# A change to a kernel

A Trainium2 kernel in Tile for eight cores. Each change is traced through the code before it is run; then its result is given, and at the end why.

## The reference

~~~python
import jax, jax.numpy as jnp
from jax import lax
import numpy as np
D_MODEL = 1024
BATCH = 1
SEQ = 256
DEPTH = 4
N_MIXERS = 3
N_A = (DEPTH + 2) // 3
N_B = (DEPTH + 1) // 3
N_C = DEPTH // 3
D_RNN = 1280
A_HEADS = 16
A_HEAD_DIM = D_RNN // A_HEADS
A_CONV = 4
LRU_C = 8.0
D_SGU = D_MODEL
SGU_CHUNK = 128
SGU_GROUPS = 8
SGU_GROUP_DIM = D_SGU // SGU_GROUPS
D_CONV = D_MODEL
C_CONV = 3
D_FF = 4 * D_MODEL
EPS = 1e-6
kernel_name = "hybrid_rglru_sgu_shortconv_trunk"
def _rmsnorm(x, g):
    x32 = x.astype(jnp.float32)
    y = x32 * lax.rsqrt(jnp.mean(x32 * x32, axis=-1, keepdims=True) + EPS)
    return y.astype(x.dtype) * g
def _causal_dwconv(x, w):
    k = w.shape[0]
    return lax.conv_general_dilated(
        x, w[:, None, :].astype(x.dtype), window_strides=(1,),
        padding=[(k - 1, 0)], dimension_numbers=("NWC", "WIO", "NWC"),
        feature_group_count=x.shape[-1])
def _lru_combine(left, right):
    a_l, b_l = left
    a_r, b_r = right
    return a_l * a_r, a_r * b_l + b_r
def _rglru_mixer(h, w_in, conv_w, conv_b, gate_a_w, gate_a_b, gate_x_w, gate_x_b, lam, w_out):
    b, s, _ = h.shape
    gate, xr = jnp.split(h @ w_in, 2, axis=-1)
    gate = jax.nn.gelu(gate)
    xr = _causal_dwconv(xr, conv_w) + conv_b
    xh = xr.reshape(b, s, A_HEADS, A_HEAD_DIM)
    r = jax.nn.sigmoid(jnp.einsum("bshi,hij->bshj", xh, gate_a_w).reshape(b, s, D_RNN) + gate_a_b)
    ig = jax.nn.sigmoid(jnp.einsum("bshi,hij->bshj", xh, gate_x_w).reshape(b, s, D_RNN) + gate_x_b)
    log_a = -LRU_C * r.astype(jnp.float32) * jax.nn.softplus(-lam.astype(jnp.float32))
    a = jnp.exp(log_a)
    u = jnp.sqrt(-jnp.expm1(2.0 * log_a)) * (ig * xr).astype(jnp.float32)
    _, hs = lax.associative_scan(_lru_combine, (a, u), axis=1)
    return (hs.astype(h.dtype) * gate) @ w_out
def _sgu_mixer(h, w_in, norm_g, w_s, s_bias, w_out):
    b, s, _ = h.shape
    z = jax.nn.gelu(h @ w_in)
    u, v = jnp.split(z, 2, axis=-1)
    v = _rmsnorm(v, norm_g)
    n_chunks = s // SGU_CHUNK
    v = v.reshape(b, n_chunks, SGU_CHUNK, SGU_GROUPS, SGU_GROUP_DIM)
    causal = jnp.tril(jnp.ones((SGU_CHUNK, SGU_CHUNK), dtype=bool))
    w_causal = jnp.where(causal[None], w_s, jnp.zeros((), w_s.dtype))
    mixed = jnp.einsum("gts,bnsgc->bntgc", w_causal, v) + s_bias.T[None, None, :, :, None]
    y = u * mixed.reshape(b, s, D_SGU)
    return y @ w_out
def _shortconv_mixer(h, w_in, conv_w, w_out):
    gb, gc, xv = jnp.split(h @ w_in, 3, axis=-1)
    y = gb * _causal_dwconv(gc * xv, conv_w)
    return y @ w_out
def _sqrelu_mlp(h, w1, w2):
    return jnp.square(jax.nn.relu(h @ w1)) @ w2
def setup_float32(seed: int = 0) -> dict:
    key = jax.random.key(0)
    ks = jax.random.split(key, 24)
    f32 = jnp.float32
    def w(k, shape, fan_in):
        return jax.random.normal(k, shape, f32) * (fan_in ** -0.5)
    def gain(k, shape):
        return 1.0 + 0.1 * jax.random.normal(k, shape, f32)
    def bias(k, shape, scale=0.1):
        return scale * jax.random.normal(k, shape, f32)
    a_c = jax.random.uniform(ks[11], (N_A, D_RNN), f32, minval=0.9, maxval=0.999)
    a0 = a_c ** (1.0 / LRU_C)
    a_lambda = jnp.log(a0) - jnp.log1p(-a0)
    return {
        "x": jax.random.normal(ks[0], (BATCH, SEQ, D_MODEL), f32),
        "norm_mix_g": gain(ks[1], (DEPTH, D_MODEL)),
        "norm_mlp_g": gain(ks[2], (DEPTH, D_MODEL)),
        "final_norm_g": gain(ks[3], (D_MODEL,)),
        "a_w_in": w(ks[4], (N_A, D_MODEL, 2 * D_RNN), D_MODEL),
        "a_conv_w": w(ks[5], (N_A, A_CONV, D_RNN), A_CONV),
        "a_conv_b": bias(ks[6], (N_A, D_RNN)),
        "a_gate_a_w": w(ks[7], (N_A, A_HEADS, A_HEAD_DIM, A_HEAD_DIM), A_HEAD_DIM),
        "a_gate_a_b": bias(ks[8], (N_A, D_RNN)),
        "a_gate_x_w": w(ks[9], (N_A, A_HEADS, A_HEAD_DIM, A_HEAD_DIM), A_HEAD_DIM),
        "a_gate_x_b": bias(ks[10], (N_A, D_RNN)),
        "a_lambda": a_lambda,
        "a_w_out": w(ks[12], (N_A, D_RNN, D_MODEL), D_RNN),
        "b_w_in": w(ks[13], (N_B, D_MODEL, 2 * D_SGU), D_MODEL),
        "b_norm_g": gain(ks[14], (N_B, D_SGU)),
        "b_w_s": w(ks[15], (N_B, SGU_GROUPS, SGU_CHUNK, SGU_CHUNK), SGU_CHUNK),
        "b_s_bias": gain(ks[16], (N_B, SGU_GROUPS, SGU_CHUNK)),
        "b_w_out": w(ks[17], (N_B, D_SGU, D_MODEL), D_SGU),
        "c_w_in": w(ks[18], (N_C, D_MODEL, 3 * D_CONV), D_MODEL),
        "c_conv_w": w(ks[19], (N_C, C_CONV, D_CONV), C_CONV),
        "c_w_out": w(ks[20], (N_C, D_CONV, D_MODEL), D_CONV),
        "mlp_w1": w(ks[21], (DEPTH, D_MODEL, D_FF), D_MODEL),
        "mlp_w2": w(ks[22], (DEPTH, D_FF, D_MODEL), D_FF),
    }
def reference_float32(x, norm_mix_g, norm_mlp_g, final_norm_g,
              a_w_in, a_conv_w, a_conv_b, a_gate_a_w, a_gate_a_b, a_gate_x_w, a_gate_x_b, a_lambda, a_w_out,
              b_w_in, b_norm_g, b_w_s, b_s_bias, b_w_out,
              c_w_in, c_conv_w, c_w_out,
              mlp_w1, mlp_w2):
    for i in range(DEPTH):
        kind, j = i % N_MIXERS, i // N_MIXERS
        h = _rmsnorm(x, norm_mix_g[i])
        if kind == 0:
            mix = _rglru_mixer(h, a_w_in[j], a_conv_w[j], a_conv_b[j], a_gate_a_w[j], a_gate_a_b[j],
                               a_gate_x_w[j], a_gate_x_b[j], a_lambda[j], a_w_out[j])
        elif kind == 1:
            mix = _sgu_mixer(h, b_w_in[j], b_norm_g[j], b_w_s[j], b_s_bias[j], b_w_out[j])
        else:
            mix = _shortconv_mixer(h, c_w_in[j], c_conv_w[j], c_w_out[j])
        x = x + mix
        x = x + _sqrelu_mlp(_rmsnorm(x, norm_mlp_g[i]), mlp_w1[i], mlp_w2[i])
    return _rmsnorm(x, final_norm_g)
_drawn_inputs = setup_float32
def setup_float32(seed=0):
    import zlib
    import numpy as np
    out = dict(_drawn_inputs(seed))
    spreads = {}
    factors = {'a_gate_a_b': 4.762}
    for name, (base, spread) in spreads.items():
        noise = np.random.default_rng([zlib.crc32(name.encode()), seed]).standard_normal(out[name].shape)
        drawn = base * np.exp(spread * noise) if base else spread * noise
        out[name] = __import__('jax').numpy.asarray(drawn.astype(out[name].dtype))
    for name, factor in factors.items():
        out[name] = (out[name] * factor).astype(out[name].dtype)
    return out
def setup_inputs():
    return {k: jnp.asarray(v).astype(jnp.bfloat16) for k, v in setup_float32(0).items()}
def reference(**inputs):
    out = reference_float32(**{k: v.astype(jnp.float32) for k, v in inputs.items()})
    return jax.tree.map(lambda v: v.astype(jnp.bfloat16), out)
~~~

## The kernel

This version passes the check below.

~~~python
import concourse.bass as bass
import concourse.tile as tile
from concourse import mybir
BF = mybir.dt.bfloat16
F32 = mybir.dt.float32
ALU = mybir.AluOpType
AF = mybir.ActivationFunctionType
GROUPS = [list(range(8))]
EPS = 1e-6
D = 1024
C0 = 0.7978845608028654
C1 = 0.044715 * C0
MESH = ("core_a", "core_b", "hbm")
def input_shard_spec():
    return {
        "a_conv_w": (None, None, MESH),
        "a_conv_b": (None, MESH),
        "a_gate_a_w": (None, MESH, None, None),
        "a_gate_a_b": (None, MESH),
        "a_gate_x_w": (None, MESH, None, None),
        "a_gate_x_b": (None, MESH),
        "a_lambda": (None, MESH),
        "a_w_out": (None, MESH, None),
        "b_norm_g": (None, MESH),
        "b_w_s": (None, MESH, None, None),
        "b_s_bias": (None, MESH, None),
        "b_w_out": (None, MESH, None),
        "c_conv_w": (None, None, MESH),
        "c_w_out": (None, MESH, None),
        "mlp_w1": (None, None, MESH),
        "mlp_w2": (None, MESH, None),
    }
class Trunk:
    def __init__(self, tc, ins, outs):
        self.tc, self.nc, self.ins, self.out = tc, tc.nc, ins, outs[0]
    def build(self, const, wts, work, xps, zps, ops):
        self.const, self.wts, self.work = const, wts, work
        self.xps, self.zps, self.ops = xps, zps, ops
        self.recv = [[const.tile([128, D], BF, name=f"recv{s}{h}") for h in range(2)] for s in range(4)] * 2
        self.gath = [[const.tile([128, 8, 128], BF, name=f"gath{s}{h}") for h in range(2)] for s in range(4)] * 2
        self.rbc = {s: [const.tile([128, 8, 16], F32, name=f"rbc{s}{h}") for h in range(2)] for s in (2, 4, 6)}
        self.vst = [const.tile([128, 8], F32, name=f"vst{h}") for h in range(2)]
        shared = [t[:] for row in self.recv[:4] + self.gath[:4] + list(self.rbc.values()) for t in row]
        shared += [t[:] for t in self.vst]
        n_sems = 16 + 16 + 6 + 2
        ET = mybir.EngineType
        order = [ET.PE, ET.DVE, ET.Activation, ET.Pool, ET.SP]
        with self.tc.collective(replica_groups=GROUPS, shared_outs=shared, sems=n_sems) as cc:
            self.cc, self.sem_i = cc, 0
            with self.tc.manual_schedule(engines=set(order)):
                self.start()
                self.run()
    def run(self):
        def adv(g, n=1):
            for _ in range(n):
                next(g, None)
        def mix(*turns):
            for g, n in zip(turns[::2], turns[1::2]):
                adv(g, n)
        def unit(g, prev):
            adv(g, 2)
            adv(prev, 2)
            adv(g)
            adv(prev)
            adv(g, 99)
        a0, a1 = [self.mixer_a(0, 0, h) for h in range(2)]
        adv(a0)
        self.first_rb(0)
        self.params_a()
        mix(a0, 2, a1, 1)
        self.first_rb(1)
        self.params_lam()
        mix(a0, 1, a1, 1, a0, 2, a1, 1)
        self.late_loads()
        adv(a1)
        self.late_gains()
        self.warm(8)
        mix(a0, 1, a1, 1, a0, 2, a1, 1, a0, 1, a1, 2, a0, 99)
        o = self.own(0, 0, "M")
        self.warm(5)
        mix(a1, 2, o, 2, a1, 99, o, 1)
        self.warm(2)
        o, m = self.own(0, 1, "M"), self.mlp(1, 0, 0)
        mix(m, 1, o, 2, m, 2, o, 1)
        self.late_constants()
        adv(m, 99)
        unit(self.mlp(1, 0, 1), self.own(1, 0, "B"))
        b0, b1 = [self.mixer_b(2, h) for h in range(2)]
        o = self.own(1, 1, "B")
        mix(b0, 2, o, 2)
        self.warm(4)
        mix(b0, 2, o, 1, b1, 1)
        self.late_diags()
        mix(b0, 1, b1, 1, b0, 1)
        self.warm(1)
        mix(b1, 2, b0, 99)
        o = self.own(2, 0, "M")
        self.warm(4)
        mix(b1, 1, o, 2, b1, 1)
        self.warm(2)
        mix(o, 1, b1, 99)
        unit(self.mlp(3, 1, 0), self.own(2, 1, "M"))
        unit(self.mlp(3, 1, 1), self.own(3, 0, "C"))
        unit(self.mixer_c(4, 0), self.own(3, 1, "C"))
        unit(self.mixer_c(4, 1), self.own(4, 0, "M"))
        unit(self.mlp(5, 2, 0), self.own(4, 1, "M"))
        unit(self.mlp(5, 2, 1), self.own(5, 0, "A"))
        a0, a1 = [self.mixer_a(6, 1, h) for h in range(2)]
        o = self.own(5, 1, "A")
        mix(a0, 3, o, 1, a0, 1, o, 2, a0, 2, a1, 2, a0, 1, a1, 2)
        self.warm(8)
        mix(a0, 2, a1, 1, a0, 1, a1, 3, a0, 99)
        self.warm(5)
        o = self.own(6, 0, "M")
        mix(a1, 2, o, 2, a1, 99, o, 1)
        self.warm(2)
        unit(self.mlp(7, 3, 0), self.own(6, 1, "M"))
        o = self.finish(0)
        unit(self.mlp(7, 3, 1), o)
        adv(o, 99)
        adv(self.finish(1), 99)
    def send(self, dst, src, **pat):
        cc = self.cc
        sem = cc.sems[self.sem_i]
        self.sem_i += 1
        inc = cc.remote_dma_broadcast_einops(dst, src, remote_sem=sem, **pat)
        cc.wait_inc(sem, inc, acquire=[dst])
    def slices(self, name, l, n, width, parts, step):
        t = self.wts.tile([128, 8, len(parts), width], BF, name=name + str(l))
        out = []
        for part in parts:
            src = self.ins[n][l][:, bass.ds(self.pid * width + part * step, width)].rearrange("(k p) c -> p k c", p=128)
            for k in range(0, 8, 4):
                out.append((t[:, k:k + 4, parts.index(part), :], src[:, k:k + 4, :]))
        return t, out
    def rows(self, name, src, n, p, cut=1):
        t = self.wts.tile([p, n, src.shape[-1]], BF, name=name)
        v = src.rearrange("(k p) c -> p k c", p=p)
        return t, [(t[:, k:k + cut, :], v[:, k:k + cut, :]) for k in range(0, n, cut)]
    def weights(self):
        ins = self.ins
        self.pid = self.nc.sync.partition_id()
        self.w_a_in, self.w_a_out, self.w1, self.w2 = [], [], [], []
        loads = {}
        for l in range(2):
            t, p = self.slices("wain", l, "a_w_in", 160, (1, 0), 1280)
            self.w_a_in.append(t)
            t, q = self.rows(f"waout{l}", ins["a_w_out"][l], 2, 80)
            self.w_a_out.append(t)
            loads["A%d" % l] = p + q
        for l in range(4):
            t, p = self.rows(f"w1{l}", ins["mlp_w1"][l], 8, 128)
            self.w1.append(t)
            t, q = self.rows(f"w2{l}", ins["mlp_w2"][l], 4, 128)
            self.w2.append(t)
            q = [(d[:, :, n * 512:n * 512 + 512], v[:, :, n * 512:n * 512 + 512]) for d, v in q for n in range(2)]
            loads["M%d" % l] = p + q
        self.w_b_in, p = self.slices("wbin", 0, "b_w_in", 128, (0, 1), 1024)
        self.w_b_out, q = self.rows("wbout", ins["b_w_out"][0], 1, 128)
        loads["B"] = p + q
        self.w_c_in, p = self.slices("wcin", 0, "c_w_in", 128, (1, 2, 0), 1024)
        self.w_c_out, q = self.rows("wcout", ins["c_w_out"][0], 1, 128)
        loads["C"] = p + q
        return loads
    def load(self, pieces):
        for dst, src in pieces:
            self.nc.sync.dma_start(out=dst, in_=src)
    def load_more(self, n):
        part, self.later = self.later[:n], self.later[n:]
        if part:
            d = part[0][0]
            self.nc.gpsimd.memset(d[0:1, 0:1] if len(d.shape) == 2 else d[0:1, 0:1, 0:1], 0.0)
            self.load(part)
    def start(self):
        nc, ins, C, work = self.nc, self.ins, self.const, self.work
        x = ins["x"][0]
        loads = self.weights()
        self.later = loads["M1"][8:] + loads["C"] + loads["M2"] + loads["A1"] + loads["M3"]
        nc.scalar.preload_act_table_set("natural_log_exp_and_others")
        x_in = []
        p1 = C.tile([32, 128], BF, name="par1")
        p2 = [C.tile([16, 80], BF, name="par2"), C.tile([8, 80], BF, name="par2b")]
        self.par8 = C.tile([80, 24], F32, name="par8T")
        self.dg = C.tile([80, 2, 8, 80], BF, name="dga")
        p3 = C.tile([44, 128], BF, name="par3")
        self.gw = C.tile([81, 2, 2, 2, 80], BF, name="gatew")
        for h in range(2):
            t = C.tile([128, D], BF, name=f"xin{h}")
            nc.scalar.dma_start(out=t[:], in_=x[h * 128:(h + 1) * 128, :])
            x_in.append(t)
            if h == 0:
                nc.scalar.dma_start(out=p1[:], in_=ins["norm_mix_g"].rearrange("l (b p) -> (l b) p", p=128))
        self.load(loads["A0"][0:2])
        x_own = C.tile([16, 2, D], BF, name="xown")
        self.load(loads["A0"][2:])
        for h in range(2):
            nc.sync.dma_start(out=x_own[:, h, :], in_=x[bass.ds(self.pid * 16 + h * 128, 16), :])
        self.load(loads["M0"])
        self.load(loads["B"])
        self.load(loads["M1"][:8])
        idf = C.tile([128, 128], F32, name="identf")
        nc.gpsimd.memset(idf[:], 1.0)
        nc.gpsimd.affine_select(out=idf[:], in_=idf[:], pattern=[[-1, 128]], compare_op=ALU.is_equal, fill=0.0, base=0, channel_multiplier=1)
        nc.gpsimd.dma_start(out=p2[0][:], in_=ins["a_conv_w"].rearrange("l t (h p) -> (l t h) p", p=80))
        nc.gpsimd.dma_start(out=p2[1][0:4, :], in_=ins["a_conv_b"].rearrange("l (h p) -> (l h) p", p=80))
        nc.gpsimd.dma_start(out=p2[1][4:8, :], in_=ins["a_lambda"].rearrange("l (h p) -> (l h) p", p=80))
        self.load_gates(0)
        ws_in = C.tile([128, 128], BF, name="wsin")
        sb_row = C.tile([1, 128], BF, name="sbrow")
        self.late_in = (p3, ws_in, sb_row)
        V = nc.vector
        zeros = C.tile([128, 128], BF, name="zerosb")
        V.memset(zeros[:], 0.0)
        self.zeros = C.tile([128, 512], BF, name="zeros5")
        V.memset(self.zeros[:], 0.0)
        self.spare = self.xps.tile([128, 512], F32, name="spare")
        self.warm(5)
        self.onesm = C.tile([128, 128], BF, name="onesm")
        V.memset(self.onesm[:], 1.0 / D)
        self.ones1 = C.tile([128, 128], F32, name="ones1")
        V.memset(self.ones1[:], 1.0)
        self.onesb = C.tile([1, 128], BF, name="onesb")
        V.memset(self.onesb[:], 1.0)
        self.eps = C.tile([128, 1], F32, name="epst")
        V.memset(self.eps[:], EPS)
        self.ln2 = C.tile([128, 1], F32, name="ln2t")
        V.memset(self.ln2[:], 0.6931471805599453)
        self.tiny = C.tile([128, 1], F32, name="tinyt")
        V.memset(self.tiny[:], 1e-37)
        self.xr = [C.tile([80, 2, 260], BF, name=f"xr{l}") for l in range(2)]
        self.hs = [C.tile([80, 2, 256], F32, name=f"hs{l}") for l in range(2)]
        self.pc = C.tile([128, 258], BF, name="pc")
        for t in self.xr:
            V.memset(t[:, :, 0:3], 0.0)
        V.memset(self.pc[:, 0:2], 0.0)
        self.xc = [C.tile([81, 2, 128], BF, name=f"xc{h}") for h in range(2)]
        for t in self.xc:
            V.memset(t[:], 1.0)
        idb = C.tile([128, 128], BF, name="identb")
        V.tensor_copy(idb[:], idf[:])
        self.idf, self.idb = idf, idb
        self.sel = C.tile([128, 16], F32, name="self32")
        V.tensor_reduce(out=self.sel[:], in_=idf[:].rearrange("p (r t) -> p t r", r=8), axis=mybir.AxisListType.X, op=ALU.add)
        self.selb = C.tile([128, 16], BF, name="selb")
        V.tensor_copy(self.selb[:], self.sel[:])
        self.sel_cur = [self.selb, self.selb]
        self.p2 = p2
        ps = self.zps.tile([128, 128], F32, name="z")
        nc.tensor.matmul(ps[:, 0:32], p1[:], idb[0:32, 0:32], start=True, stop=True)
        self.warm(1)
        self.g_mix = C.tile([128, 32], F32, name="gmix")
        V.tensor_copy(self.g_mix[:], ps[:, 0:32])
        self.h_cur, self.rb_cur, rstd = [], [], []
        for h in range(2):
            ms = C.tile([128, 1], F32, name=f"ms{h}")
            nc.scalar.activation(self.w1[3][:, 0:2, :], x_in[h][:].rearrange("p (a b) -> p a b", a=2), AF.Square, scale=1.0 / 32.0, accum_out=ms[:])
            self.rsqrt(ms[:], ms[:])
            rstd.append(ms)
        for h in range(2):
            hT = work.tile([128, D], BF, name="snd")[:].rearrange("p (b t) -> p b t", b=8)
            for n in range(2):
                ps = self.ops.tile([128, 4, 128], F32, name="o")
                for j in range(4):
                    b = n * 4 + j
                    nc.tensor.matmul(ps[:, j, :], x_in[h][:, b * 128:(b + 1) * 128], idb[:], start=True, stop=True)
                V.tensor_tensor(out=hT[:, n * 4:n * 4 + 4, :], in0=ps[:], in1=self.g_mix[:, n * 4:n * 4 + 4].unsqueeze(2).to_broadcast([128, 4, 128]), op=ALU.mult)
            self.h_cur.append(hT)
            self.warm(2 - h)
        self.rstd0 = rstd
        self.params_taps()
        self.load_gains()
        xp = self.xps.tile([128, 2, 8, 16], F32, name="xp")
        self.xp = [xp[:, h] for h in range(2)]
        nc.tensor.matmul(xp[:], zeros[:], self.zeros[:, 0:256], start=True, stop=True)
        self.xp_init = x_own
    def params_taps(self):
        nc, idb = self.nc, self.idb
        ps = self.zps.tile([128, 128], F32, name="z")
        nc.tensor.matmul(ps[0:80, 0:16], self.p2[0][:], idb[0:16, 0:16], start=True, stop=True)
        nc.scalar.activation(self.par8[:, 0:16], ps[0:80, 0:16], AF.Copy)
        self.diag_a(nc.gpsimd, 0)
    def params_a(self):
        nc, idb = self.nc, self.idb
        ps = self.zps.tile([128, 128], F32, name="z")
        nc.tensor.matmul(ps[0:80, 0:8], self.p2[1][:], idb[0:8, 0:8], start=True, stop=True)
        nc.scalar.activation(self.par8[:, 16:24], ps[0:80, 0:8], AF.Copy)
    def params_lam(self):
        nc, C, V = self.nc, self.const, self.nc.vector
        lam = self.par8[:, 20:24]
        t = C.tile([80, 4], F32, name="lamt")
        t2 = C.tile([80, 4], F32, name="lamt2")
        nc.scalar.activation(t[:], lam, AF.Abs)
        nc.scalar.activation(t[:], t[:], AF.Exp, scale=-1.0)
        nc.scalar.activation(t[:], t[:], AF.Ln, bias=self.ones1[0:80, 0:1])
        V.tensor_scalar(out=t2[:], in0=lam, scalar1=-1.0, scalar2=0.0, op0=ALU.mult, op1=ALU.max)
        V.tensor_tensor(out=t[:], in0=t[:], in1=t2[:], op=ALU.add)
        V.tensor_scalar(out=t[:], in0=t[:], scalar1=16.0, scalar2=1e-37, op0=ALU.mult, op1=ALU.max)
        self.lnc = C.tile([80, 4], F32, name="lnc")
        nc.scalar.activation(self.lnc[:], t[:], AF.Ln)
    def first_rb(self, h):
        ps = self.zps.tile([128, 128], F32, name="z")
        self.nc.tensor.matmul(ps[:], self.rstd0[h][:].to_broadcast([128, 128]), self.idf[:], start=True, stop=True)
        rb = self.work.tile([128, 8, 16], F32, name="rb0")
        self.nc.vector.tensor_copy(rb[:].rearrange("p r t -> p (r t)"), ps[:])
        self.rb_cur.append(rb)
    def load_gates(self, l):
        q = self.nc.gpsimd
        for g, nm in enumerate(("a", "x")):
            q.dma_start(out=self.gw[0:80, l, g, :, :], in_=self.ins[f"a_gate_{nm}_w"][l].rearrange("h i j -> i h j"))
            q.dma_start(out=self.gw[80:81, l, g, :, :], in_=self.ins[f"a_gate_{nm}_b"][l:l + 1].rearrange("o (h j) -> o h j", h=2))
    def init_xp(self, h):
        nc = self.nc
        x_own = self.xp_init
        for b in range(8):
            nc.tensor.matmul(self.xp[h][:, b, :], x_own[:, h, b * 128:(b + 1) * 128], self.idb[0:16, 0:16], start=False, stop=True, skip_group_check=True)
    def warm(self, n):
        for _ in range(n):
            self.nc.tensor.matmul(self.spare[:], self.zeros[:, 0:128], self.zeros[:], start=True, stop=True)
    def diag_a(self, eng, l):
        eng.tensor_tensor(
            out=self.dg[:, l], in0=self.idb[0:80, 0:80].unsqueeze(1).to_broadcast([80, 8, 80]),
            in1=self.par8[:, l * 8:l * 8 + 8].unsqueeze(2).to_broadcast([80, 8, 80]), op=ALU.mult)
    def late_gains(self):
        ps = self.zps.tile([128, 128], F32, name="z")
        self.nc.tensor.matmul(ps[:, 0:44], self.late_in[0][:], self.idb[0:44, 0:44], start=True, stop=True)
        self.par = self.const.tile([128, 44], F32, name="parT")
        self.nc.vector.tensor_copy(self.par[:], ps[:, 0:44])
    def load_gains(self):
        ins, p3 = self.ins, self.late_in[0]
        for o, n, src in ((0, 32, ins["norm_mlp_g"].rearrange("l (b p) -> (l b) p", p=128)), (32, 8, ins["final_norm_g"].rearrange("(b p) -> b p", p=128)),
                          (40, 1, ins["b_norm_g"][:, :]), (41, 3, ins["c_conv_w"][0])):
            self.nc.gpsimd.dma_start(out=p3[o:o + n, :], in_=src)
    def late_loads(self):
        _, ws_in, sb_row = self.late_in
        self.nc.gpsimd.dma_start(out=ws_in[:], in_=self.ins["b_w_s"][0, 0])
        self.nc.gpsimd.dma_start(out=sb_row[:], in_=self.ins["b_s_bias"][0])
        self.load_gates(1)
    def late_diags(self):
        nc, C, idb = self.nc, self.const, self.idb
        self.dc = C.tile([128, 3, 128], BF, name="dgc")
        nc.gpsimd.tensor_tensor(
            out=self.dc[:], in0=idb[:].unsqueeze(1).to_broadcast([128, 3, 128]),
            in1=self.par[:, 41:44].unsqueeze(2).to_broadcast([128, 3, 128]), op=ALU.mult)
        self.diag_a(nc.gpsimd, 1)
    def late_constants(self):
        nc, C, V, idb = self.nc, self.const, self.nc.vector, self.idb
        _, ws_in, sb_row = self.late_in
        ps = self.zps.tile([128, 128], F32, name="z")
        nc.tensor.matmul(ps[:], ws_in[:], idb[:], start=True, stop=True)
        self.wsT = C.tile([128, 128], BF, name="wsT")
        V.tensor_copy(self.wsT[:], ps[:])
        nc.gpsimd.affine_select(out=self.wsT[:], in_=self.wsT[:], pattern=[[1, 128]], compare_op=ALU.is_ge, fill=0.0, base=0, channel_multiplier=-1)
        ps = self.zps.tile([128, 128], F32, name="z")
        nc.tensor.matmul(ps[:], self.onesb[:], sb_row[:], start=True, stop=True)
        self.sbias = C.tile([128, 128], F32, name="sbias")
        V.tensor_copy(self.sbias[:], ps[:])
    def rsqrt(self, out, in_, p=128):
        nc = self.nc
        nc.scalar.activation(out, in_, AF.Ln, bias=self.eps[0:p])
        nc.scalar.activation(out, out, AF.Exp, scale=-0.5)
    def hblk(self, h, b):
        t = self.h_cur[h]
        return t[:, b, :]
    def rb(self, h, p=128, n=1):
        v = self.rb_cur[h][0:p].rearrange("p r t -> p (r t)")
        return v if n == 1 else v.unsqueeze(1).to_broadcast([p, n, 128])
    def project(self, s, h, lhs, rhs):
        nc = self.nc
        snd = self.work.tile([128, D], BF, name="snd")
        ps = [self.ops.tile([128, 512], F32, name="o") for _ in range(2)]
        last = len(lhs) - 1
        first = range(max(1, len(lhs) // 2))
        rest = range(len(first), len(lhs))
        for ks in (first, rest):
            for n in range(2):
                if n and len(lhs) == 1 and ks is first:
                    yield
                for k in ks:
                    nc.tensor.matmul(ps[n][:], lhs[k], rhs(k, slice(n * 512, (n + 1) * 512)), start=k == 0, stop=k == last)
            if ks is first and len(lhs) == 4:
                yield
        nc.scalar.activation(snd[:, 0:512], ps[0][:], AF.Copy)
        nc.vector.tensor_copy(snd[:, 512:1024], ps[1][:])
        self.send(self.recv[s][h][:], snd[:], rearrange="R (S t) f -> S (R t) f")
        self.load_more({(0, 0): 4, (0, 1): 4, (2, 0): 6, (2, 1): 4, (5, 0): 2, (5, 1): 4, (6, 0): 6, (6, 1): 6}.get((s, h), 3))
    def own(self, s, h, nxt):
        nc, work = self.nc, self.work
        xp, r = self.xp[h], self.recv[s][h]
        for b in range(8):
            nc.tensor.matmul(xp[:, b, :], r[:, b * 128:(b + 1) * 128], self.sel_cur[h][:], start=False, stop=True, skip_group_check=True)
        yield
        layer = (s + 1) // 2
        g = self.par[:, 8 * layer:8 * layer + 8] if nxt == "M" else self.g_mix[:, 8 * layer:8 * layer + 8]
        xg = work.tile([128, 8, 16], BF, name="xg")
        nc.vector.tensor_tensor(out=xg[:], in0=xp[:], in1=g.unsqueeze(2).to_broadcast([128, 8, 16]), op=ALU.mult)
        self.send(self.gath[s][h][:], xg[:].rearrange("p b t -> p (b t)"), repeat="R p f -> S p R f")
        self.h_cur[h] = self.gath[s][h][:].rearrange("p r (b t) -> p b r t", b=8)
        sq = work.tile([128, 8, 16], BF, name="sq")
        nc.scalar.activation(sq[:], xp[:], AF.Square)
        yield
        st = self.stats(sq)
        if nxt == "M":
            ri = work.tile([128, 16], F32, name="ri")
            nc.vector.tensor_scalar(out=ri[:], in0=st, scalar1=EPS, scalar2=None, op0=ALU.add)
            nc.vector.reciprocal(out=ri[:], in_=ri[:])
            self.scale_sel(h, ri)
        else:
            rs = work.tile([128, 16], F32, name="rs")
            self.rsqrt(rs[:], st)
            self.send(self.rbc[s + 1][h][:], rs[:], repeat="R p f -> S p R f")
            self.rb_cur[h] = self.rbc[s + 1][h]
            if nxt == "C":
                self.scale_sel(h, rs)
            else:
                self.sel_cur[h] = self.selb
    def stats(self, sq):
        st = self.zps.tile([128, 16], F32, name="z")
        for b in range(8):
            self.nc.tensor.matmul(st[:], self.onesm[:], sq[:, b, :], start=b == 0, stop=b == 7)
        return st[:]
    def scale_sel(self, h, f):
        t = self.work.tile([128, 16], BF, name="selx")
        self.nc.vector.tensor_tensor(out=t[:], in0=self.sel[:], in1=f[:], op=ALU.mult)
        self.sel_cur[h] = t
    def gelu_exp(self, t):
        nc = self.nc
        nc.scalar.activation(t, t, AF.Exp, scale=-2.0 * C1)
        nc.scalar.activation(t, t, AF.Ln, bias=self.ones1[0:t.shape[0], 0:1])
        nc.scalar.activation(t, t, AF.Exp, scale=-1.0)
    def gelu_poly(self, t, x):
        self.nc.vector.scalar_tensor_tensor(out=t, in0=t, scalar=C0 / C1, in1=x, op0=ALU.add, op1=ALU.mult)
    def mlp(self, s, l, h):
        nc = self.nc
        hid = self.work.tile([128, 4, 128], BF, name="hid")
        for f in range(0, 4, 2):
            ps = self.zps.tile([128, 2, 128], F32, name="z")
            for j in range(2):
                for k in range(8):
                    nc.tensor.matmul(ps[:, j, :], self.w1[l][:, k, (f + j) * 128:(f + j + 1) * 128], self.hblk(h, k), start=k == 0, stop=k == 7)
            r = self.work.tile([128, 2, 128], F32, name="relu")
            nc.scalar.activation(r[:], ps[:], AF.Relu)
            nc.vector.tensor_tensor(out=hid[:, f:f + 2, :], in0=ps[:], in1=r[:], op=ALU.mult)
            yield
        yield from self.project(s, h, [hid[:, k, :] for k in range(4)], lambda k, c: self.w2[l][:, k, c])
    def mixer_a(self, s, l, h):
        nc, work = self.nc, self.work
        w = self.w_a_in[l]
        V, S = nc.vector, nc.scalar
        xr, hs, o = self.xr[l], self.hs[l], h * 128
        def proj(part):
            z = self.zps.tile([80, 2, 128], F32, name="z")
            for hd in range(2):
                for k in range(8):
                    nc.tensor.matmul(z[:, hd, :], w[:, k, part, hd * 80:(hd + 1) * 80], self.hblk(h, k), start=k == 0, stop=k == 7)
            return z
        def tile(name):
            return work.tile([80, 2, 128], F32, name=name)
        zx = proj(0)
        yield
        zg = proj(1)
        V.tensor_tensor(out=xr[:, :, 3 + o:131 + o], in0=zx[:], in1=self.rb(h, 80, 2), op=ALU.mult)
        yield
        cv = self.zps.tile([80, 2, 128], F32, name="z")
        for hd in range(2):
            for tap in range(4):
                nc.tensor.matmul(cv[:, hd, :], self.dg[:, l, tap * 2 + hd, :], xr[:, hd, o + tap:o + tap + 128], start=tap == 0, stop=tap == 3)
        gx, gt = tile("a_gx"), tile("a_gt")
        V.tensor_tensor(out=gx[:], in0=zg[:], in1=self.rb(h, 80, 2), op=ALU.mult)
        nc.gpsimd.tensor_tensor(out=gt[:], in0=gx[:], in1=gx[:], op=ALU.mult)
        yield
        xc = self.xc[h]
        for hd in range(2):
            cb = self.par8[:, 16 + l * 2 + hd:17 + l * 2 + hd]
            V.tensor_scalar(out=xc[0:80, hd, :], in0=cv[:, hd, :], scalar1=cb, scalar2=None, op0=ALU.add)
        q = self.zps.tile([80, 2, 2, 128], F32, name="z")
        for g in range(2):
            for hd in range(2):
                nc.tensor.matmul(q[:, g, hd, :], self.gw[:, l, g, hd, :], xc[:, hd, :], start=True, stop=True)
        yield
        self.gelu_poly(gt[:], gx[:])
        e = work.tile([80, 3, 2, 128], F32, name="a_e")
        S.activation(e[:, 0:2], q[:], AF.Exp, scale=-1.0)
        S.activation(e[:, 2], gt[:], AF.Exp, scale=-2.0 * C1)
        yield
        S.activation(e[:], e[:], AF.Ln, bias=self.ones1[0:80, 0:1])
        yield
        ww, a, m, lo = tile("a_w"), tile("a_a"), tile("a_m"), tile("a_lo")
        sg = work.tile([80, 2, 2, 128], F32, name="a_sg")
        for hd in range(2):
            S.activation(ww[:, hd, :], e[:, 0, hd, :], AF.Exp, scale=-1.0, bias=self.lnc[:, l * 2 + hd:l * 2 + hd + 1])
        S.activation(a[:], ww[:], AF.Exp, scale=-0.5)
        V.scalar_tensor_tensor(out=lo[:], in0=ww[:], scalar=2.0, in1=ww[:], op0=ALU.subtract, op1=ALU.mult)
        V.scalar_tensor_tensor(out=m[:], in0=a[:], scalar=2.0, in1=a[:], op0=ALU.mult, op1=ALU.mult)
        V.scalar_tensor_tensor(out=m[:], in0=m[:], scalar=2.0, in1=lo[:], op0=ALU.subtract, op1=ALU.min)
        yield
        S.activation(sg[:], e[:, 1:3], AF.Exp, scale=-1.0)
        V.tensor_tensor(out=lo[:], in0=sg[:, 0], in1=xc[0:80], op=ALU.mult)
        nc.gpsimd.tensor_tensor(out=gt[:], in0=sg[:, 1], in1=gx[:], op=ALU.mult)
        yield
        S.activation(m[:], m[:], AF.Ln, scale=-0.5, bias=self.tiny[0:80])
        S.activation(m[:], m[:], AF.Exp, scale=0.5)
        V.tensor_tensor(out=lo[:], in0=lo[:], in1=m[:], op=ALU.mult)
        yield
        if s == 0:
            self.init_xp(h)
        y = work.tile([80, 2, 128], BF, name="a_y")
        for hd in range(2):
            init = 0.0 if h == 0 else hs[:, hd, o - 1:o]
            V.tensor_tensor_scan(out=hs[:, hd, o:o + 128], data0=a[:, hd, :], data1=lo[:, hd, :], initial=init, op0=ALU.mult, op1=ALU.add)
        for hd in range(2):
            V.tensor_tensor(out=y[:, hd, :], in0=hs[:, hd, o:o + 128], in1=gt[:, hd, :], op=ALU.mult)
        yield
        yield from self.project(s, h, [y[:, k, :] for k in range(2)], lambda k, c: self.w_a_out[l][:, k, c])
    def mixer_b(self, s, h):
        nc, work = self.nc, self.work
        w = self.w_b_in
        z = self.zps.tile([128, 2, 128], F32, name="z")
        for part in range(2):
            for k in range(8):
                nc.tensor.matmul(z[:, part, :], w[:, k, part, :], self.hblk(h, k), start=k == 0, stop=k == 7)
        yield
        x = work.tile([128, 2, 128], F32, name="b_x")
        t = work.tile([128, 2, 128], F32, name="b_t")
        nc.vector.tensor_tensor(out=x[:], in0=z[:], in1=self.rb(h, 128, 2), op=ALU.mult)
        nc.scalar.activation(t[:], x[:], AF.Square)
        self.gelu_poly(t[:], x[:])
        yield
        self.gelu_exp(t[:])
        v = work.tile([128, 128], BF, name="b_v")
        nc.vector.tensor_tensor(out=v[:], in0=t[:, 1], in1=x[:, 1], op=ALU.mult)
        yield
        sq = work.tile([128, 128], BF, name="b_sq")
        nc.scalar.activation(sq[:], v[:], AF.Square)
        ss = self.zps.tile([128, 1], F32, name="z")
        nc.tensor.matmul(ss[:], sq[:], self.onesm[:, 0:1], start=True, stop=True)
        sv = work.tile([128, 1], F32, name="b_sv")
        nc.vector.tensor_copy(sv[:], ss[:])
        self.send(self.vst[h][:], sv[:], repeat="R p f -> S p (R f)")
        vt = self.zps.tile([128, 128], F32, name="z")
        nc.tensor.matmul(vt[:], v[:], self.idb[:], start=True, stop=True)
        u = work.tile([128, 128], F32, name="b_u")
        nc.vector.tensor_tensor(out=u[:], in0=t[:, 0], in1=x[:, 0], op=ALU.mult)
        yield
        rv = work.tile([128, 1], F32, name="b_rv")
        nc.vector.tensor_reduce(out=rv[:], in_=self.vst[h][:], axis=mybir.AxisListType.X, op=ALU.add)
        self.rsqrt(rv[:], rv[:])
        vs = work.tile([128, 128], BF, name="b_vs")
        nc.vector.tensor_scalar(out=vs[:], in0=vt[:], scalar1=rv[:], scalar2=None, op0=ALU.mult)
        mx = self.zps.tile([128, 128], F32, name="z")
        nc.tensor.matmul(mx[:], vs[:], self.wsT[:], start=True, stop=True)
        yield
        m = work.tile([128, 128], F32, name="b_m")
        nc.vector.scalar_tensor_tensor(out=m[:], in0=mx[:], scalar=self.par[:, 40:41], in1=self.sbias[:], op0=ALU.mult, op1=ALU.add)
        y = work.tile([128, 128], BF, name="b_y")
        nc.vector.tensor_tensor(out=y[:], in0=m[:], in1=u[:], op=ALU.mult)
        yield
        yield from self.project(s, h, [y[:]], lambda k, c: self.w_b_out[:, 0, c])
    def mixer_c(self, s, h):
        nc, work = self.nc, self.work
        w, o = self.w_c_in, h * 128
        z = []
        for part in range(3):
            ps = self.zps.tile([128, 128], F32, name="z")
            for k in range(8):
                nc.tensor.matmul(ps[:], w[:, k, part, :], self.hblk(h, k), start=k == 0, stop=k == 7)
            z.append(ps)
        gc, xv, gb = z
        yield
        t = work.tile([128, 128], F32, name="c_t")
        nc.vector.tensor_tensor(out=t[:], in0=self.rb(h), in1=self.rb(h), op=ALU.mult)
        nc.vector.tensor_tensor(out=t[:], in0=gc[:], in1=t[:], op=ALU.mult)
        nc.vector.tensor_tensor(out=self.pc[:, 2 + o:130 + o], in0=xv[:], in1=t[:], op=ALU.mult)
        gbs = work.tile([128, 128], F32, name="c_gb")
        nc.scalar.activation(gbs[:], gb[:], AF.Copy)
        cv = self.zps.tile([128, 128], F32, name="z")
        for tap in range(3):
            nc.tensor.matmul(cv[:], self.dc[:, tap, :], self.pc[:, o + tap:o + tap + 128], start=tap == 0, stop=tap == 2)
        y = work.tile([128, 128], BF, name="c_y")
        nc.vector.tensor_tensor(out=y[:], in0=cv[:], in1=gbs[:], op=ALU.mult)
        yield
        yield from self.project(s, h, [y[:]], lambda k, c: self.w_c_out[:, 0, c])
    def finish(self, h):
        nc, work = self.nc, self.work
        xp, r = self.xp[h], self.recv[7][h]
        for b in range(8):
            nc.tensor.matmul(xp[:, b, :], r[:, b * 128:(b + 1) * 128], self.sel_cur[h][:], start=False, stop=True, skip_group_check=True)
        yield
        sq = work.tile([128, 8, 16], BF, name="sq")
        nc.scalar.activation(sq[:], xp[:], AF.Square)
        xg = work.tile([128, 8, 16], F32, name="fxg")
        nc.vector.tensor_tensor(out=xg[:], in0=xp[:], in1=self.par[:, 32:40].unsqueeze(2).to_broadcast([128, 8, 16]), op=ALU.mult)
        yield
        st = self.stats(sq)
        rs = work.tile([128, 16], F32, name="rs")
        self.rsqrt(rs[:], st)
        y = work.tile([128, 8, 16], BF, name="fy")
        nc.vector.tensor_tensor(out=y[:], in0=xg[:], in1=rs[:].unsqueeze(1).to_broadcast([128, 8, 16]), op=ALU.mult)
        yield
        yo = work.tile([16, D], BF, name="fyo")
        for n in range(2):
            ps = self.ops.tile([128, 512], F32, name="o")
            for j in range(4):
                nc.tensor.matmul(ps[0:16, j * 128:(j + 1) * 128], y[:, n * 4 + j, :], self.idb[:], start=True, stop=True)
            if n:
                nc.vector.tensor_copy(yo[:, 512:1024], ps[0:16, :])
            else:
                nc.scalar.activation(yo[:, 0:512], ps[0:16, :], AF.Copy)
        g = self.gath[7][h][:].rearrange("p r f -> p (r f)")
        self.send(g, yo[:], repeat="R t f -> S (R t) f")
        nc.sync.dma_start(out=self.out[0, h * 128:(h + 1) * 128, :], in_=g)
def kernel(tc, ins, outs):
    trunk = Trunk(tc, ins, outs)
    with (
        tc.sbuf_pool(name="const", bufs=1) as const,
        tc.sbuf_pool(name="wts", bufs=1) as wts,
        tc.sbuf_pool(name="work", bufs=2) as work,
        tc.psum_pool(name="xps", bufs=1) as xps,
        tc.psum_pool(name="zps", bufs=4) as zps,
        tc.psum_pool(name="ops", bufs=2) as ops,
    ):
        trunk.build(const, wts, work, xps, zps, ops)
~~~

## The check

Each version is built for the chip and then run in the instruction-level simulator with its race detector on. The run must end, and the outputs must be finite and agree with the reference within bounds. A version can fail by a data race, a semaphore race, a deadlock, NaN or inf, wrong values, a read of memory that it has not written, or a refusal by the build. The simulator fills memory that was never written with NaN and refuses most reads of bytes that still belong to an earlier tile. Tile gives a tile its slot at its first write; tiles of one tag take their slots in the order in which the code first writes them, while other ready work may be reordered; a deadlock over slots is found when the kernel is built.

## Change 1, to the kernel above

~~~diff
--- before.py
+++ after.py
@@ -42,7 +42,7 @@
         self.vst = [const.tile([128, 8], F32, name=f"vst{h}") for h in range(2)]
         shared = [t[:] for row in self.recv[:4] + self.gath[:4] + list(self.rbc.values()) for t in row]
         shared += [t[:] for t in self.vst]
-        n_sems = 16 + 16 + 6 + 2
+        n_sems = 16 + 17 + 6 + 2
         ET = mybir.EngineType
         order = [ET.PE, ET.DVE, ET.Activation, ET.Pool, ET.SP]
         with self.tc.collective(replica_groups=GROUPS, shared_outs=shared, sems=n_sems) as cc:
@@ -67,17 +67,19 @@
         adv(a0)
         self.first_rb(0)
         self.params_a()
-        mix(a0, 2, a1, 1)
+        adv(a0)
+        self.params_lam()
+        mix(a0, 1, a1, 1, a0, 1)
         self.first_rb(1)
-        self.params_lam()
-        mix(a0, 1, a1, 1, a0, 2, a1, 1)
+        mix(a1, 1, a0, 2, a1, 1)
+        self.load_gains()
         self.late_loads()
         adv(a1)
-        self.late_gains()
-        self.warm(8)
+        self.warm(12)
         mix(a0, 1, a1, 1, a0, 2, a1, 1, a0, 1, a1, 2, a0, 99)
         o = self.own(0, 0, "M")
-        self.warm(5)
+        self.warm(6)
+        self.late_gains()
         mix(a1, 2, o, 2, a1, 99, o, 1)
         self.warm(2)
         o, m = self.own(0, 1, "M"), self.mlp(1, 0, 0)
@@ -92,8 +94,7 @@
         mix(b0, 2, o, 1, b1, 1)
         self.late_diags()
         mix(b0, 1, b1, 1, b0, 1)
-        self.warm(1)
-        mix(b1, 2, b0, 99)
+        mix(b1, 1, b0, 99, b1, 1)
         o = self.own(2, 0, "M")
         self.warm(4)
         mix(b1, 1, o, 2, b1, 1)
@@ -102,13 +103,19 @@
         unit(self.mlp(3, 1, 0), self.own(2, 1, "M"))
         unit(self.mlp(3, 1, 1), self.own(3, 0, "C"))
         unit(self.mixer_c(4, 0), self.own(3, 1, "C"))
+        self.warm(1)
         unit(self.mixer_c(4, 1), self.own(4, 0, "M"))
         unit(self.mlp(5, 2, 0), self.own(4, 1, "M"))
         unit(self.mlp(5, 2, 1), self.own(5, 0, "A"))
         a0, a1 = [self.mixer_a(6, 1, h) for h in range(2)]
         o = self.own(5, 1, "A")
-        mix(a0, 3, o, 1, a0, 1, o, 2, a0, 2, a1, 2, a0, 1, a1, 2)
-        self.warm(8)
+        mix(a0, 3, o, 1, a0, 1, o, 2)
+        self.load_more(8)
+        self.warm(2)
+        mix(a0, 2, a1, 2, a0, 1, a1, 1)
+        self.warm(3)
+        adv(a1)
+        self.warm(3)
         mix(a0, 2, a1, 1, a0, 1, a1, 3, a0, 99)
         self.warm(5)
         o = self.own(6, 0, "M")
@@ -179,9 +186,9 @@
         nc.scalar.preload_act_table_set("natural_log_exp_and_others")
         x_in = []
         p1 = C.tile([32, 128], BF, name="par1")
-        p2 = [C.tile([16, 80], BF, name="par2"), C.tile([8, 80], BF, name="par2b")]
-        self.par8 = C.tile([80, 24], F32, name="par8T")
-        self.dg = C.tile([80, 2, 8, 80], BF, name="dga")
+        p2 = [C.tile([16, 80], BF, name="par2"), C.tile([4, 80], BF, name="par2b")]
+        self.par8 = C.tile([80, 20], F32, name="par8T")
+        self.dg = C.tile([81, 2, 8, 80], BF, name="dga")
         p3 = C.tile([44, 128], BF, name="par3")
         self.gw = C.tile([81, 2, 2, 2, 80], BF, name="gatew")
         for h in range(2):
@@ -198,12 +205,12 @@
         self.load(loads["M0"])
         self.load(loads["B"])
         self.load(loads["M1"][:8])
+        nc.vector.memset(self.dg[:], 0.0)
         idf = C.tile([128, 128], F32, name="identf")
         nc.gpsimd.memset(idf[:], 1.0)
         nc.gpsimd.affine_select(out=idf[:], in_=idf[:], pattern=[[-1, 128]], compare_op=ALU.is_equal, fill=0.0, base=0, channel_multiplier=1)
         nc.gpsimd.dma_start(out=p2[0][:], in_=ins["a_conv_w"].rearrange("l t (h p) -> (l t h) p", p=80))
-        nc.gpsimd.dma_start(out=p2[1][0:4, :], in_=ins["a_conv_b"].rearrange("l (h p) -> (l h) p", p=80))
-        nc.gpsimd.dma_start(out=p2[1][4:8, :], in_=ins["a_lambda"].rearrange("l (h p) -> (l h) p", p=80))
+        nc.gpsimd.dma_start(out=p2[1][:], in_=ins["a_lambda"].rearrange("l (h p) -> (l h) p", p=80))
         self.load_gates(0)
         ws_in = C.tile([128, 128], BF, name="wsin")
         sb_row = C.tile([1, 128], BF, name="sbrow")
@@ -227,11 +234,12 @@
         V.memset(self.ln2[:], 0.6931471805599453)
         self.tiny = C.tile([128, 1], F32, name="tinyt")
         V.memset(self.tiny[:], 1e-37)
-        self.xr = [C.tile([80, 2, 260], BF, name=f"xr{l}") for l in range(2)]
+        self.xr = [C.tile([81, 2, 260], BF, name=f"xr{l}") for l in range(2)]
         self.hs = [C.tile([80, 2, 256], F32, name=f"hs{l}") for l in range(2)]
         self.pc = C.tile([128, 258], BF, name="pc")
         for t in self.xr:
-            V.memset(t[:, :, 0:3], 0.0)
+            V.memset(t[:], 1.0)
+            V.memset(t[0:80, :, 0:3], 0.0)
         V.memset(self.pc[:, 0:2], 0.0)
         self.xc = [C.tile([81, 2, 128], BF, name=f"xc{h}") for h in range(2)]
         for t in self.xc:
@@ -268,7 +276,6 @@
             self.warm(2 - h)
         self.rstd0 = rstd
         self.params_taps()
-        self.load_gains()
         xp = self.xps.tile([128, 2, 8, 16], F32, name="xp")
         self.xp = [xp[:, h] for h in range(2)]
         nc.tensor.matmul(xp[:], zeros[:], self.zeros[:, 0:256], start=True, stop=True)
@@ -282,11 +289,11 @@
     def params_a(self):
         nc, idb = self.nc, self.idb
         ps = self.zps.tile([128, 128], F32, name="z")
-        nc.tensor.matmul(ps[0:80, 0:8], self.p2[1][:], idb[0:8, 0:8], start=True, stop=True)
-        nc.scalar.activation(self.par8[:, 16:24], ps[0:80, 0:8], AF.Copy)
+        nc.tensor.matmul(ps[0:80, 0:4], self.p2[1][:], idb[0:4, 0:4], start=True, stop=True)
+        nc.scalar.activation(self.par8[:, 16:20], ps[0:80, 0:4], AF.Copy)
     def params_lam(self):
         nc, C, V = self.nc, self.const, self.nc.vector
-        lam = self.par8[:, 20:24]
+        lam = self.par8[:, 16:20]
         t = C.tile([80, 4], F32, name="lamt")
         t2 = C.tile([80, 4], F32, name="lamt2")
         nc.scalar.activation(t[:], lam, AF.Abs)
@@ -308,6 +315,7 @@
         for g, nm in enumerate(("a", "x")):
             q.dma_start(out=self.gw[0:80, l, g, :, :], in_=self.ins[f"a_gate_{nm}_w"][l].rearrange("h i j -> i h j"))
             q.dma_start(out=self.gw[80:81, l, g, :, :], in_=self.ins[f"a_gate_{nm}_b"][l:l + 1].rearrange("o (h j) -> o h j", h=2))
+        q.dma_start(out=self.dg[80:81, l, 6:8, :], in_=self.ins["a_conv_b"][l:l + 1].rearrange("o (h j) -> o h j", h=2))
     def init_xp(self, h):
         nc = self.nc
         x_own = self.xp_init
@@ -318,7 +326,7 @@
             self.nc.tensor.matmul(self.spare[:], self.zeros[:, 0:128], self.zeros[:], start=True, stop=True)
     def diag_a(self, eng, l):
         eng.tensor_tensor(
-            out=self.dg[:, l], in0=self.idb[0:80, 0:80].unsqueeze(1).to_broadcast([80, 8, 80]),
+            out=self.dg[0:80, l], in0=self.idb[0:80, 0:80].unsqueeze(1).to_broadcast([80, 8, 80]),
             in1=self.par8[:, l * 8:l * 8 + 8].unsqueeze(2).to_broadcast([80, 8, 80]), op=ALU.mult)
     def late_gains(self):
         ps = self.zps.tile([128, 128], F32, name="z")
@@ -382,7 +390,7 @@
         nc.scalar.activation(snd[:, 0:512], ps[0][:], AF.Copy)
         nc.vector.tensor_copy(snd[:, 512:1024], ps[1][:])
         self.send(self.recv[s][h][:], snd[:], rearrange="R (S t) f -> S (R t) f")
-        self.load_more({(0, 0): 4, (0, 1): 4, (2, 0): 6, (2, 1): 4, (5, 0): 2, (5, 1): 4, (6, 0): 6, (6, 1): 6}.get((s, h), 3))
+        self.load_more({(0, 0): 4, (0, 1): 4, (2, 0): 6, (2, 1): 4, (5, 0): 2, (5, 1): 4, (6, 0): 4}.get((s, h), 3))
     def own(self, s, h, nxt):
         nc, work = self.nc, self.work
         xp, r = self.xp[h], self.recv[s][h]
@@ -458,7 +466,7 @@
         zx = proj(0)
         yield
         zg = proj(1)
-        V.tensor_tensor(out=xr[:, :, 3 + o:131 + o], in0=zx[:], in1=self.rb(h, 80, 2), op=ALU.mult)
+        V.tensor_tensor(out=xr[0:80, :, 3 + o:131 + o], in0=zx[:], in1=self.rb(h, 80, 2), op=ALU.mult)
         yield
         cv = self.zps.tile([80, 2, 128], F32, name="z")
         for hd in range(2):
@@ -469,9 +477,7 @@
         nc.gpsimd.tensor_tensor(out=gt[:], in0=gx[:], in1=gx[:], op=ALU.mult)
         yield
         xc = self.xc[h]
-        for hd in range(2):
-            cb = self.par8[:, 16 + l * 2 + hd:17 + l * 2 + hd]
-            V.tensor_scalar(out=xc[0:80, hd, :], in0=cv[:, hd, :], scalar1=cb, scalar2=None, op0=ALU.add)
+        V.tensor_copy(xc[0:80], cv[:])
         q = self.zps.tile([80, 2, 2, 128], F32, name="z")
         for g in range(2):
             for hd in range(2):
@@ -565,6 +571,7 @@
                 nc.tensor.matmul(ps[:], w[:, k, part, :], self.hblk(h, k), start=k == 0, stop=k == 7)
             z.append(ps)
         gc, xv, gb = z
+        self.warm(1)
         yield
         t = work.tile([128, 128], F32, name="c_t")
         nc.vector.tensor_tensor(out=t[:], in0=self.rb(h), in1=self.rb(h), op=ALU.mult)
@@ -587,27 +594,32 @@
         yield
         sq = work.tile([128, 8, 16], BF, name="sq")
         nc.scalar.activation(sq[:], xp[:], AF.Square)
-        xg = work.tile([128, 8, 16], F32, name="fxg")
+        xg = work.tile([128, 8, 16], BF, name="xg")
         nc.vector.tensor_tensor(out=xg[:], in0=xp[:], in1=self.par[:, 32:40].unsqueeze(2).to_broadcast([128, 8, 16]), op=ALU.mult)
         yield
-        st = self.stats(sq)
-        rs = work.tile([128, 16], F32, name="rs")
-        self.rsqrt(rs[:], st)
-        y = work.tile([128, 8, 16], BF, name="fy")
-        nc.vector.tensor_tensor(out=y[:], in0=xg[:], in1=rs[:].unsqueeze(1).to_broadcast([128, 8, 16]), op=ALU.mult)
+        st = self.zps.tile([16, 1], F32, name="z")
+        for b in range(8):
+            nc.tensor.matmul(st[:], sq[:, b, :], self.onesm[:, 0:1], start=b == 0, stop=b == 7)
+        rs = work.tile([16, 1], F32, name="frs")
+        self.rsqrt(rs[:], st[:], 16)
         yield
         yo = work.tile([16, D], BF, name="fyo")
-        for n in range(2):
-            ps = self.ops.tile([128, 512], F32, name="o")
-            for j in range(4):
-                nc.tensor.matmul(ps[0:16, j * 128:(j + 1) * 128], y[:, n * 4 + j, :], self.idb[:], start=True, stop=True)
-            if n:
-                nc.vector.tensor_copy(yo[:, 512:1024], ps[0:16, :])
-            else:
-                nc.scalar.activation(yo[:, 0:512], ps[0:16, :], AF.Copy)
         g = self.gath[7][h][:].rearrange("p r f -> p (r f)")
-        self.send(g, yo[:], repeat="R t f -> S (R t) f")
-        nc.sync.dma_start(out=self.out[0, h * 128:(h + 1) * 128, :], in_=g)
+        ps = [self.ops.tile([128, 512], F32, name="o") for _ in range(2)]
+        for b in range(8):
+            nc.tensor.matmul(ps[b // 4][0:16, b % 4 * 128:(b % 4 + 1) * 128], xg[:, b, :], self.idb[:], start=True, stop=True)
+        nc.scalar.activation(yo[:, 0:512], ps[0][0:16, :], AF.Copy, scale=rs[:])
+        nc.vector.tensor_scalar(out=yo[:, 512:1024], in0=ps[1][0:16, :], scalar1=rs[:], scalar2=None, op0=ALU.mult)
+        out = self.out[0, h * 128:(h + 1) * 128, :]
+        if h == 0:
+            self.send(g, yo[:], repeat="R t f -> S (R t) f")
+            nc.sync.dma_start(out=out, in_=g)
+            self.warm(5)
+        else:
+            for n, q in enumerate((nc.sync, nc.scalar)):
+                c = slice(n * 512, (n + 1) * 512)
+                self.send(g[:, c], yo[:, c], repeat="R t f -> S (R t) f")
+                q.dma_start(out=out[:, c], in_=g[:, c])
 def kernel(tc, ins, outs):
     trunk = Trunk(tc, ins, outs)
     with (
~~~

### Trace

**Step 1. The hunks in order.**
- `n_sems` goes from 40 to 41.
- `run`, start: `params_lam` moves ahead of `first_rb(1)`; `load_gains` moves from `start` into `run`; `late_gains` moves after `own(0, 0, "M")` is created; warm counts change.
- `run`, mixer B: `b1` step 4 now follows `b0`'s projection.
- `run`, later: one warm between the C units; `load_more(8)` inside the second A block; more warms on `spare`.
- `start`: `par2b` becomes [4,80], `par8` [80,20], `dg` [81,2,8,80] with a memset, `xr` [81,2,260] filled with 1.0.
- `params_a`/`params_lam`: lambda moves to columns 16:20.
- `load_gates`: a new DMA into `dg[80:81, l, 6:8, :]`. `diag_a` and the `xr` write are restricted to 0:80.
- `project`: the (6,0) count becomes 4 and (6,1) falls to the default 3.
- `mixer_a`: the bias add becomes a copy. `mixer_c`: one warm.
- `finish`: statistics become [16,1], `xg` becomes BF under tag `xg`, scaling moves to evacuation, and h=1 sends two halves.

**Step 2. Does every send have a semaphore?** `project` runs for s=0..7 and two halves: 16. `own` runs for s=0..6: 14 gather sends. `rbc` sends happen for nxt B, C and A: 6. `vst` sends: 2. `finish` sends 1 for h=0 and 2 for h=1: 3. The sum is 41, and `16 + 17 + 6 + 2` is 41. The last index is 40, so nothing runs off the list, and each half-send has its own semaphore.

**Step 3. Is the convolution bias right when carried as row 80?** The matmul uses `self.dg[:, l, tap * 2 + hd, :]`, now [81,80], against `xr[:, hd, o + tap:o + tap + 128]`, now [81,128]. The contraction is 81 on both sides.
Row 80 of `dg` is zero from `nc.vector.memset(self.dg[:], 0.0)`, except indices 6 and 7, written by the DMA from `a_conv_b[l:l+1]` seen as [1,2,80]. Index 6 is tap 3, hd 0; index 7 is tap 3, hd 1. The bias therefore enters once per head, in bf16 as stored.
Row 80 of `xr` is 1.0 in every column: `V.memset(t[:], 1.0)` covers it, the zeroing touches `t[0:80, :, 0:3]`, and the projection writes `xr[0:80, ...]`. For h=1, tap 3, the columns read are 131..258, all inside 260.
The sum is the convolution plus bias, so `V.tensor_copy(xc[0:80], cv[:])` leaves the same value. Shapes are [80,2,128] on both sides, and row 80 of `xc` stays 1.0.

**Step 4. Are the writes to `dg` ordered and complete?** In code order the memset stands before `self.load_gates(0)`, so the DMA to row 80 follows it, as does `diag_a` on rows 0:80. For l=1, `late_loads` calls `load_gates(1)` and `late_diags` calls `diag_a(.., 1)`, both before mixer A at s=6. Both layers' row 80 are initialised. Rows 0:80 and row 80 do not overlap, and Tile tracks the overlaps with the memset. The 81-row tiles start at partition 0.

**Step 5. Lambda columns.** `p2[1]` is [4,80], fully filled by the lambda DMA. The matmul with `idb[0:4, 0:4]` gives [80,4], copied to `par8[:, 16:20]`; `lam` reads 16:20. `lnc` keeps index `l * 2 + hd`, at most 3. No reader of old columns 20:24 or of `cb` remains. `diag_a` uses columns 0:16.

**Step 6. Does the new order in `run` starve a slot or read early?** Mixer A for s=0: a0 step 1, `first_rb(0)`, `params_a`, a0 step 2, `params_lam`, a0 step 3, a1 step 1, a0 step 4, `first_rb(1)`, a1 step 2, a0 steps 5 and 6, a1 steps 3 and 4.
a1 step 2 needs `rb_cur[1]`, appended just before. `lnc` is first read in a0 step 7.
The `z` tiles in order are zx0, rb0, params, zg0, cv0, zx1, q0, rb1, zg1, cv1, q1. With four slots, zx0 (read in a0 step 2) is done with before cv0 in code, zg0 (read in a0 step 3) before rb1, cv0 (read in a0 step 4) before zg1, and q0 (read in a0 step 5) before q1. Each last read is coded before the reuse, so no cycle forms.

**Step 7. `p3` and `par`.** `load_gains` fills rows 0:32, 32:40, 40 and 41:44, all 44. It precedes `late_gains`, which reads `late_in[0]`. `self.par` is first read in `own(0,0)` step 2. The generator was only created before `late_gains`; its body begins in the following `mix`. `late_diags` comes later still.

**Step 8. Mixer B.** After b0 step 6: b1 step 3, b0 steps 7 and 8, b1 step 4. b1's ss and vt are read in b1 steps 4 and 5; b0's are already finished. `own(2,0)` reads `recv[2][0]` after b0's send, as needed. All cores run one sequence, so semaphore numbering agrees.

**Step 9. Do the weights all arrive before use?** `later` holds 8 + 7 + 16 + 6 + 16 = 53 pieces. The cumulative counts are 4, 8, 11, 14, 20, 24, 27, 30, 33, 36, 38, 42; then `load_more(8)` gives 50, and (6,0) with 4 reaches 53. M3 covers pieces 37..52, and `mlp(7,3,0)` starts after both s=6 projections. A1 (31..36) is in by 42. The piece at index 42 is a 3-D slice, which the memset's index form accepts.

**Step 10. `finish` values.** `st` accumulates `sq[:, b, :]` (K=128, M=16) against `onesm[:, 0:1]`, value 1/1024, over b=0..7: mean square per token, [16,1]. `rsqrt` uses `eps[0:16]`. The identity matmuls turn `xg[:, b, :]` into [16,128], token on the partition, so a [16,1] scale is the right broadcast.
Is that scale legal? The Trainium skill's ScalarE page gives scale as a per-partition pointer operand, and its VectorE page allows a [P,1] scalar. Whether the builder restricts `AF.Copy` with a pointer scale is not printed; the page names special operand handling for Copy without a prohibition.
ScalarE reads `ps[0]` and VectorE `ps[1]`, two `o` slots in different banks. `xg` has the same shape and dtype as in `own`, two buffers. One bf16 rounding moves ahead of the scale, which is small.

**Step 11. The split sends.** `g[:, c]` is [128,512] and `yo[:, c]` is [16,512], matching `R t f -> S (R t) f`. The halves are disjoint columns. Could a peer still read `gath[3][1]`, the same tile? Its readers are `mixer_c(4,1)`, with later exchanges consuming data from every core before s=7 ends. Each output DMA reads only its acquired half. If the first wait blocks an engine, every core has sent that half before it.

**Step 12. Added warms.** They write `spare`, which nobody reads, from TensorE alone with fixed operands. No bank is shared with another tile.

**Step 13. Weighing.** No fault was found. The riskiest new access is row 80 of `dg` and `xr` in the convolution; the memset of `dg` before `load_gates(0)` and `V.memset(t[:], 1.0)` close it. The remaining doubt lies in builder rules for the pointer scale on Copy and the sliced remote destination. The forecast is a pass.

Verdict before the run: it passes the check (chance of passing: 87 in 100).

### Result

The version passed the check.

## Why change 1 passed

A near version gave wrong values:

~~~text
AssertionError: relative error 3.305307e-01 > 2e-2
assert 0.33053066818551835 < 0.02
~~~

From that version to this one:

~~~diff
--- before.py
+++ after.py
@@ -206,4 +206,5 @@
         self.load(loads["B"])
         self.load(loads["M1"][:8])
+        nc.vector.memset(self.dg[:], 0.0)
         idf = C.tile([128, 128], F32, name="identf")
         nc.gpsimd.memset(idf[:], 1.0)
@@ -234,5 +235,4 @@
         self.tiny = C.tile([128, 1], F32, name="tinyt")
         V.memset(self.tiny[:], 1e-37)
-        V.memset(self.dg[:], 0.0)
         self.xr = [C.tile([81, 2, 260], BF, name=f"xr{l}") for l in range(2)]
         self.hs = [C.tile([80, 2, 256], F32, name=f"hs{l}") for l in range(2)]
~~~

The place most easily broken is row 80 of `dg`, which now carries the convolution bias. Three writers touch `dg`: a memset of the whole tile, the `a_conv_b` DMA inside `load_gates`, and `diag_a` on rows 0:80. Tile keeps overlapping writes in code order, so the last one written in code wins. In the passing version `nc.vector.memset(self.dg[:], 0.0)` stands before `self.load_gates(0)`. The zeros therefore land first and the bias survives in indices 6 and 7.

The near version differs only in that memset's place: `V.memset(self.dg[:], 0.0)` stood after `self.load_gates(0)`. Tile ordered it after the DMA and it cleared the layer 0 bias. The taps survived, because `diag_a` runs later, in `params_taps`. Layer 1 survived too, because `load_gates(1)` comes in `late_loads`. Mixer A at s=0 thus ran without its convolution bias. The outcome was finite but wrong, with no race: `relative error 3.305307e-01 > 2e-2`. The message names no buffer, but the two versions differ in nothing else.

The deciding rule, program order among tracked overlapping writes, comes from Tile and the code. The rest of the path holds: `V.memset(t[:], 1.0)` fills row 80 of `xr`, and later writes stop at row 79.

The trace in hindsight. The forecast was right. Step 4 decided it: "In code order the memset stands before `self.load_gates(0)`". Step 3 closed the values of row 80. Recounted, 16 + 14 + 6 + 2 + 3 sends make 41, and the 53 later pieces are all loaded by (6,0). 

Step 10 left the pointer scale on `AF.Copy` open, and step 13 also named the sliced remote destination; the pass settles both for this build and simulator, while a chip run is not run. Step 11's "If the first wait blocks an engine" rested on a guess: `wait_inc` here executes nothing and holds no engine by itself; it is the DMA that reads the acquired half that waits.

To carry over. When a change packs a loaded row into a tile that is also cleared whole, check that the clear stands in code before every load into that tile. Tile orders the two faithfully, so a clear placed later erases the data without any race report.
